# Forward pass of a mixed-layer network with conditioned mixture-of-experts blocks

A Trainium2 kernel in Tile, and a series of changes to it. Each change is traced through the code, then its result is given.

The kernel keeps 256 rows of 1024 features in `self.x` and runs its phases one after another: `phase_ab`, `phase_ffn`, `phase_ml`, `phase_ffn`, `phase_even`, `phase_moe`, `phase_odd`, `phase_moe` and `final`. Weights stream by DMA into a ring of `[128, WT]` slots; where `split` is used, each is cut into a high and a low F32R part, and TensorE sums three products in PSUM banks that ScalarE and VectorE evacuate. The conditioning columns are made on the side: `ada` loads `wada` tiles into `wa` slots, and VectorE multiplies each tile by a row of `self.cb` and sums it through `accum_out` into `adac` and `adax`. Later phases read `adac` through `adacol`, and `ctx_norm` reads `adax` directly. Waits follow from the order in which the code accesses each tile, and a slot is handed on only after all accesses to its earlier tile.

## The inputs

The reference program's inputs, by name, type and shape:

~~~text
x: float32 [1, 256, 1024]
pre_mix_g: float32 [2, 1024]
post_mix_g: float32 [2, 1024]
pre_ffn_g: float32 [2, 1024]
post_ffn_g: float32 [2, 1024]
ab_w_in: float32 [1, 1024, 2048]
ab_b_in: float32 [1, 2048]
conf_conv_w: float32 [1, 31, 512]
conf_conv_b: float32 [1, 512]
conf_ln_g: float32 [1, 512]
conf_ln_b: float32 [1, 512]
lru_conv_w: float32 [1, 4, 512]
lru_conv_b: float32 [1, 512]
lru_w_a: float32 [1, 8, 64, 64]
lru_b_a: float32 [1, 8, 64]
lru_w_x: float32 [1, 8, 64, 64]
lru_b_x: float32 [1, 8, 64]
lru_lambda: float32 [1, 512]
ab_w_out: float32 [1, 1024, 1024]
ml_w_in: float32 [1, 1024, 3088]
ml_b_in: float32 [1, 3088]
ml_head_g: float32 [1, 1024]
ml_w_out: float32 [1, 1024, 1024]
ffn_w_gate: float32 [2, 1024, 2816]
ffn_w_up: float32 [2, 1024, 2816]
ffn_w_down: float32 [2, 2816, 1024]
c_2: float32 [1, 1024]
ctx_2: float32 [1, 256, 1024]
c_ctx_2: float32 [1024]
w_ada_2: float32 [2, 1024, 6144]
b_ada_2: float32 [2, 6144]
g_norm1_2: float32 [2, 1024]
g_norm2_2: float32 [2, 1024]
g_final_2: float32 [1024]
w_in_even_2: float32 [1, 1024, 1792]
attn_sink_2: float32 [1, 8]
g_sgu_2: float32 [1, 512]
w_spatial_2: float32 [1, 8, 128, 128]
b_spatial_2: float32 [1, 8, 128]
w_out_even_2: float32 [1, 1024, 1024]
w_in_odd_2: float32 [1, 1024, 3072]
conv_w_2: float32 [1, 3, 1024]
w_out_odd_2: float32 [1, 1024, 1024]
w_router_group_2: float32 [2, 1024, 4]
b_router_group_2: float32 [2, 4]
w_router_expert_2: float32 [2, 1024, 32]
b_router_expert_2: float32 [2, 32]
w_gate_2: float32 [2, 32, 1024, 512]
w_up_2: float32 [2, 32, 1024, 512]
w_down_2: float32 [2, 32, 512, 1024]
~~~

## The kernel

This version passes the check below. Parts that the changes do not touch are left out, as marked.

~~~python
from contextlib import ExitStack, contextmanager
import numpy as np
import concourse.bass as bass
import concourse.tile as tile
from concourse import mybir
from concourse._compat import with_exitstack
from concourse.bass import ds
F32 = mybir.dt.float32
F32R = mybir.dt.float32r
U32 = mybir.dt.uint32
AF = mybir.ActivationFunctionType
ALU = mybir.AluOpType
AX = mybir.AxisListType
PSUM = bass.MemoryType.PSUM
S = 256
D = 1024
DFF = 2816
EPS = 1e-6
NEXP = 32
SLOT = 64
WT = 2048
SPB = 6
R1 = 3
ADAB = 2
# ... lines 25 to 27 left out
LAST = 4
SPO = 3
LASTO = 3
SPN = 512
FINE = 6
EARLY = 3
GK = 7
NTAP = 1
NSPL = 4
KMID = 25
KEND = 28
ADAN = 10
ADA1 = 20
ADA3 = 44
TAPS = [(3, range(i, min(i + 8, 31))) for i in range(0, 31, 8)] + [(2, range(i, i + 8)) for i in range(31 - 8 * NTAP, 31, 8)]
def chunks(w):
    f = w.shape[1]
    a = w.reshape(8, 128, f // 128, 128).transpose(2, 1, 0, 3)
    return [a[i].reshape(128, 1024) for i in range(f // 128)]
def krows(w):
    return [w[i * 128:(i + 1) * 128] for i in range(w.shape[0] // 128)]
def halves(w):
    r = []
    for h in range(2):
        for i in range(0, w.shape[0], 256):
            a = w[i:i + 256, 512 * h:512 * h + 512]
            r.append(a.reshape(2, 128, 512).transpose(1, 0, 2).reshape(128, 1024))
    return r
PCOLS = {}
_n = 0
for _name, _w in [
    ("g_mix", 16), ("g_ffn", 16), ("ab_b", 16), ("cconv_b", 4), ("cln_g", 4), ("cln_b", 4),
    ("lconv_b", 4), ("lru_ba", 4), ("lru_bx", 4), ("lam", 4), ("lconv_w", 16), ("cconv_w", 124),
    ("ml_qkb", 8), ("ml_gb", 1), ("g_n1", 16), ("g_n2", 16), ("oconv_w", 24), ("bsp", 8), ("sink", 8), ("bada", 96),
]:
    PCOLS[_name] = (_n, _w)
    _n += _w
NPC = _n
CST = {}
# ... lines 67 to 73 left out
NCST = _n
BROW = {"post_mix0": 0, "post_ffn0": 1, "post_mix1": 2, "post_ffn1": 3, "ml_vb": 4, "ml_ob": 5,
        "head_g": 6, "g_final": 7, "g_sgu": 8, "c": 9, "cctx": 10, "rb": 11}
def consts():
    f = np.float32
    c = np.zeros((128, NCST), f)
    def put(name, v):
        o, w = CST[name]
        c[:, o:o + w] = v
# ... lines 83 to 90 left out
    cols = np.tile(np.arange(64, dtype=f), 4)
# ... lines 92 to 94 left out
    put("rc", np.tile(np.cos(ang.astype(np.float64)), (2, 1)))
    put("rs", np.tile(np.sin(ang.astype(np.float64)), (2, 1)))
# ... lines 97 to 114 left out
    def bd(w):
        r = np.zeros((128, 4, 128), f)
        for h in range(8):
            o = 64 * (h % 2)
            r[o:o + 64, h // 2, o:o + 64] = w[0, h]
        return r.reshape(128, 512)
# ... lines 121 to 165 left out
    def put(name, v):
        o, w = PCOLS[name]
        pc[:, o:o + w] = v
    def col(v):
        return np.asarray(v).reshape(-1, 128).T
# ... lines 171 to 217 left out
class K:
    def __init__(self, ctx, tc, A, out):
        self.ctx, self.tc, self.A, self.out = ctx, tc, A, out
        nc = self.nc = tc.nc
        self.const = ctx.enter_context(tc.tile_pool(name="const", bufs=1))
        self.sm = ctx.enter_context(tc.tile_pool(name="sm", bufs=4))
        self.taps = {}
        c = self.const
        self.x = c.tile([128, 2, D], F32, name="x")
        for t in range(2):
            nc.sync.dma_start(self.x[:, t], A["x"][128 * t:128 * t + 128])
        self.pc = c.tile([128, NPC], F32, name="pc")
        nc.scalar.dma_start(self.pc, A["pcol"])
        self.n_cst = CST["mlmask"][0]
        self.cst = c.tile([128, self.n_cst], F32, name="cst")
        nc.scalar.dma_start(self.cst, A["cst"][:, :self.n_cst])
        self.ident = self.cs("ident")
        self.mhalf = c.tile([128, 16], F32, name="mhalf")
# ... lines 236 to 243 left out
    def splitting(self, n):
        with self.tc.tile_pool(name="sp", bufs=n) as self.sp:
            yield
    @contextmanager
    def banks(self, **n):
        with ExitStack() as es:
            for name, k in n.items():
                setattr(self, name, es.enter_context(self.tc.tile_pool(name=name, bufs=k, space=PSUM)))
            yield
    @contextmanager
    def background(self):
        p = self.tc.cur_priority
        self.tc.cur_priority = p + 1000000
        yield
        self.tc.cur_priority = p
    def ring(self, es, n, side=None):
        self.n_pool += 1
        pool = es.enter_context(self.tc.tile_pool(name=f"ring{self.n_pool}", bufs=n, **({"side": side} if side else {})))
        self.slots = [pool] * n + self.slots
        es.callback(lambda: setattr(self, "slots", [p for p in self.slots if p is not pool]))
    def slot(self):
        pool = self.slots.pop(0)
        self.slots.append(pool)
        return pool.tile([128, WT], F32, name="w")
    def cs(self, name):
        o, w = CST[name]
        if o >= self.n_cst:
            o -= self.n_cst
            return self.cst2[:, o:o + w]
        return self.cst[:, o:o + w]
    def pcol(self, name, i):
        o, w = PCOLS[name]
        return self.pc[:, o + i:o + i + 1]
    def brow(self, name, n=D):
        t = self.brp.tile([128, D], F32, name="brow")
        i = BROW[name]
        self.nc.scalar.dma_start(t[:, :n], self.A["brow"][i:i + 1, :n].to_broadcast([128, n]))
        return t
    def next_w(self):
        return self.split(self.raw_w())
    def raw_w(self):
        i = self.n_w
        self.n_w += 1
        if i % 2 == 0:
            self.cur_w = self.slot()
            self.nc.sync.dma_start(self.cur_w, self.A["wst"][i // 2])
        return self.cur_w[:, (i % 2) * 1024:(i % 2) * 1024 + 1024]
    def split(self, w):
        n = w.shape[-1]
        hi = self.sp.tile([128, n], F32R, name="hi")
        lo = self.sp.tile([128, n], F32R, name="lo")
# ... lines 295 to 302 left out
    def split_parts(self, hi, lo, w, n, step):
        for i in range(0, n, step):
            c = slice(i, i + step)
            self.nc.scalar.activation(hi[:, c], w[:, c], AF.Copy)
            self.nc.vector.tensor_sub(lo[:, c], w[:, c], hi[:, c].bitcast(F32))
    def split_to(self, hi, lo, v, eng=None):
        if eng == "v":
            self.nc.vector.tensor_copy(hi, v)
        else:
            self.nc.scalar.activation(hi, v, AF.Copy)
        return self.nc.vector.tensor_sub(lo, v, hi.bitcast(F32))
    def mm(self, *a, **k):
        self.nc.tensor.matmul(*a, **k)
    def bank(self):
        return self.ps.tile([128, 512], F32, name="ps")
    def ws(self, xT, w=None, bank=None):
        hi, lo = w or self.next_w()
        hi = hi.rearrange("p (k f) -> p k f", k=8)
        lo = lo.rearrange("p (k f) -> p k f", k=8)
        o = (bank or self.bank)()[:, :S]
        xh, xl = xT
        for k in range(8):
            self.mm(o, hi[:, k], xh[:, k], start=(k == 0), stop=False)
            self.mm(o, hi[:, k], xl[:, k], start=False, stop=False)
            self.mm(o, lo[:, k], xh[:, k], start=False, stop=(k == 7))
        return o
    def acc4(self):
        return [[self.pa.tile([128, 512], F32, name="pa") for _ in range(2)] for _ in range(2)]
    def passes(self, y):
        if len(y) == 1:
            return [(y[0], self.raw_w())]
        hi, lo = self.next_w()
        return [(y[0], hi), (y[0], lo), (y[1], hi)]
    def ts(self, acc, y, first, last):
        ps = self.passes(y)
        for t in range(2):
            self.ts_t(acc, ps, t, first, last)
    def ts_t(self, acc, ps, t, first, last):
        c = slice(t * 128, t * 128 + 128)
        for i, (lhs, rhs) in enumerate(ps):
            for h in range(2):
                self.mm(acc[t][h], lhs[:, c], rhs[:, h * 512:h * 512 + 512], start=first and i == 0,
                        stop=last and i == len(ps) - 1)
    def acc2(self):
        return [self.pa.tile([128, 512], F32, name="pa") for _ in range(2)]
    def half(self, xT, acc=None):
        acc = acc or self.acc2()
        for kp in range(4):
            w = self.next_w()
            for t in range(2):
                self.half_t(acc[t], xT, w, kp, t)
        return acc
# ... lines 355 to 362 left out
    def norm_half(self, acc, *args, **kw):
        ws = []
        def between(*xT):
            for kp in range(4):
                ws.append(self.next_w())
                self.half_t(acc[0], xT, ws[kp], kp, 0)
        xT = self.norm_T(*args, between=between, **kw)
        for kp in range(4):
            self.half_t(acc[1], xT, ws[kp], kp, 1)
        return xT
    def ts_last(self, acc, ys, finish, first=False):
        ps = [self.passes(y) for y in ys]
        n = len(ys) - 1
        for t in range(2):
            for i, p in enumerate(ps):
                self.ts_t(acc, p, t, first and i == 0, i == n)
            finish(t)
    def rstd(self, ss, n, w=1):
        nc = self.nc
        ms = self.sm.tile([128, 16], F32, name="ms")
        nc.vector.tensor_scalar(ms[:, :w], ss, 1.0 / n, EPS, op0=ALU.mult, op1=ALU.add)
        rs = self.sm.tile([128, 16], F32, name="rs")
        nc.gpsimd.tensor_tensor(rs[:, :w], ms[:, :w], self.mhalf[:, :w], op=ALU.pow)
        return rs[:, :w]
    def sumsq(self, v):
        j = self.wk.tile([128, 512], mybir.dt.bfloat16, name="junk", bufs=2)
        ss = self.sm.tile([128, 2], F32, name="ss")
        self.nc.scalar.activation(j[:, :v.shape[-1]], v, AF.Square, accum_out=ss[:, 0:1])
        return ss[:, 0:1]
    def meansq(self, hs, ss=None):
        if ss is None:
            ss = self.sm.tile([128, 2], F32, name="ss")
        for h, v in enumerate(hs):
            if v is None:
                continue
            j = self.wk.tile([128, 512], mybir.dt.bfloat16, name="junk", bufs=2)
            self.nc.scalar.activation(j, v, AF.Square, scale=1.0 / 32, accum_out=ss[:, h:h + 1])
        return ss
    def rstd2(self, ss):
        nc = self.nc
        ms = self.sm.tile([128, 1], F32, name="ms2")
        nc.vector.tensor_scalar(ms, ss[:, 0:1], ss[:, 1:2], EPS, op0=ALU.add, op1=ALU.add)
        rs = self.sm.tile([128, 1], F32, name="rs2")
        self.last_pow = nc.gpsimd.tensor_tensor(rs, ms, self.mhalf[:, 0:1], op=ALU.pow)
        return rs
    def xhalf(self, x, t):
        return [x[:, t, 0:512], x[:, t, 512:1024]]
    def norm_T(self, x, gcol, shcol=None, pool=None, xn=None, banks=None, rs=None, between=None):
        nc, tc = self.nc, self.tc
        self.fine = FINE
        hi = pool.tile([128, 8, S], F32R, name="xTh")
        lo = pool.tile([128, 8, S], F32R, name="xTl")
        if xn is None:
            xn = self.wk.tile([128, 2, D], F32, name="xn", bufs=1)
        banks = banks or [self.pa.tile([128, 512], F32, name="pa") for _ in range(4)]
        def evict(k, c):
            o = 256 * (k % 2)
            p = banks[k // 2][:, o + c.start:o + c.stop]
            if shcol is None:
                i = nc.scalar.activation(hi[:, k, c], p, AF.Copy, scale=gcol(k))
                j = nc.vector.scalar_tensor_tensor(lo[:, k, c], p, gcol(k), hi[:, k, c].bitcast(F32),
                                                   op0=ALU.mult, op1=ALU.subtract)
            else:
                v = self.wk.tile([128, S], F32, name="hm")[:, c]
                i = nc.scalar.activation(v, p, AF.Identity, scale=gcol(k), bias=shcol(k))
                j = self.split_to(hi[:, k, c], lo[:, k, c], v, "v")
            return i, j
        for t in range(2):
            c = slice(128 * t, 128 * t + 128)
            r = rs[t] if rs else self.rstd2(self.meansq(self.xhalf(x, t)))
            with ExitStack() as es:
                if between and t == 0:
                    es.enter_context(self.ahead())
                nc.vector.tensor_scalar(xn[:, t], x[:, t], r, None, op0=ALU.mult)
                for k in range(8):
                    o = 256 * (k % 2) + 128 * t
                    nc.tensor.transpose(banks[k // 2][:, o:o + 128], xn[:, t, k * 128:k * 128 + 128], self.ident)
                if between:
                    for k in range(8):
                        self.gates = evict(k, c)
            if between and t == 0:
                between(hi, lo)
        if not between:
            for k in range(8):
                i = evict(k, slice(0, S))
                if k == GK:
                    self.gates = i
        return hi, lo
    @contextmanager
    def ahead(self):
        p = self.tc.cur_priority
        self.tc.cur_priority = self.early
        yield
        self.tc.cur_priority = p
    def post(self, acc, g):
        nc = self.nc
        self.xrs, self.early = [None, None], None
        def finish(t):
            ss = self.meansq(acc[t])
            tmp = self.wk.tile([128, 2, 512], F32, name="ptmp", bufs=self.n_tmp)
# ... lines 463 to 467 left out
    def add_x(self, t, tmp, rs=None):
        nc = self.nc
        ss = self.sm.tile([128, 2], F32, name="xss")
# ... lines 471 to 478 left out
        self.early = self.early or self.tc.cur_priority
    def tap(self, name, ap):
        if name in self.taps:
            self.nc.sync.dma_start(self.taps[name], ap)
def phase_ab(self):
    nc, tc = self.nc, self.tc
    with ExitStack() as es:
        es.enter_context(self.banks(ps=4, pa=4))
        p = es.enter_context(tc.tile_pool(name="ab", bufs=1))
        w2 = es.enter_context(tc.tile_pool(name="ab2", bufs=2))
        gpost = self.brow("post_mix0")
        ones = p.tile([128, 1], F32, name="ones")
# ... lines 491 to 493 left out
        sc = p.tile([128, 8, 4], F32, name="lamt")
# ... lines 495 to 503 left out
        y = p.tile([128, 4, S + 32], F32, name="yconf")
        nc.vector.memset(y[:, :, 0:32], 0.0)
        for c in range(4):
            pg = self.ws(xT)
            sg = w2.tile([128, S], F32, name="sg")
# ... lines 509 to 511 left out
        rec = p.tile([128, 4, S + 4], F32, name="rec")
        nc.vector.memset(rec[:, :, 0:4], 0.0)
        gate = p.tile([128, 4, S], F32, name="gate")
# ... lines 515 to 522 left out
        def conv_pe(taps):
            for c, ks in taps:
                d = self.raw_w().rearrange("p (k c) -> p k c", k=8)
                for j, k in enumerate(ks):
                    self.mm(pz[c][:, :S], d[:, j], y[:, c, 2 + k:2 + k + S], start=(k == n_dve[c]), stop=(k == 30))
        conv_pe(TAPS[:1])
        lrug = self.raw_w().rearrange("p (a c f) -> p a c f", a=2, c=4)
        xr = p.tile([128, 4, S], F32, name="xr")
        r = p.tile([128, 4, S], F32, name="r")
        ii = p.tile([128, 4, S], F32, name="ii")
        for c in range(4):
# ... lines 534 to 538 left out
            for j, dst, b in ((0, r, "lru_ba"), (1, ii, "lru_bx")):
                ps = self.ps.tile([128, 512], F32, name="ps")
                self.mm(ps[:, :S], lrug[:, j, c], xr[:, c], start=True, stop=True)
                i = nc.scalar.activation(dst[:, c], ps[:, :S], AF.Sigmoid, bias=self.pcol(b, c))
        z = p.tile([128, 4, S], F32, name="z")
# ... lines 544 to 547 left out
        a = p.tile([128, 4, S], F32, name="a")
        T = rec[:, :, 4:]
# ... lines 550 to 578 left out
        ps = self.ps.tile([128, 512], F32, name="ps")
# ... lines 580 to 589 left out
        vr = self.sm.tile([128, 2], F32, name="vr")
        nc.vector.tensor_scalar(vr, pv[:, 0:2], EPS, None, op0=ALU.add)
        sd = self.sm.tile([128, 2], F32, name="sd")
# ... lines 593 to 597 left out
        for c in range(4):
            nc.vector.tensor_mul(z[:, c], z[:, c], ps[:, :S])
            nc.scalar.activation(z[:, c], z[:, c], AF.Silu, scale=self.pcol("cln_g", c), bias=self.pcol("cln_b", c))
        self.cond()
        acc = self.acc4()
        yh, yl = xT
# ... lines 604 to 607 left out
        for j in range(8 - LAST):
            self.ts(acc, ys[j], j == 0, False)
        self.ts_last(acc, ys[8 - LAST:], self.post(acc, gpost))
    self.tap("x1", self.x.rearrange("p t d -> p (t d)"))
# ... lines 612 to 625 left out
def phase_ffn(self, l, tiles):
    nc, tc = self.nc, self.tc
    with ExitStack() as es:
        es.enter_context(self.banks(pa=4, ps=4))
        p = es.enter_context(tc.tile_pool(name="ffn", bufs=1))
        w2 = es.enter_context(tc.tile_pool(name="ffn2", bufs=3))
        gpost = self.brow(f"post_ffn{l}")
        adap = es.enter_context(tc.tile_pool(name="adap", bufs=1))
        xT = self.norm_T(self.x, lambda k: self.pcol("g_ffn", 8 * l + k), pool=p, rs=self.xrs)
        acc = self.acc4()
        NC = DFF // 128
        def gate_up(c):
            g, u = self.ws2(xT, 2), None
            u = self.ws2(xT, 2)
            r = []
            for i in range(2):
                sg = w2.tile([128, S], F32, name="sg")
                nc.scalar.activation(sg, g[i], AF.Silu)
                y = w2.tile([128, S], F32, name="y")
                nc.vector.tensor_mul(y, u[i], sg)
                yh = w2.tile([128, S], F32R, name="yh", bufs=5)
                yl = w2.tile([128, S], F32R, name="yl", bufs=5)
                self.split_to(yh, yl, y)
                r.append((yh, yl))
            return r
        def down(c, ys):
            for i in range(2):
                self.ts(acc, ys[i], c + i == 0, c + i == NC - 1)
        prev = None
        for c in range(0, NC, 2):
            ys = gate_up(c)
            n = c // 2
            m = len(tiles)
            self.ada(adap, tiles[m * n // ADAN:m * (n + 1) // ADAN])
            if prev is not None and c < NC - 2:
                down(*prev)
            before, prev = prev, (c, ys)
        for i in range(4 - LAST):
            self.ts(acc, before[1][i], False, False) if i < 2 else None
        ys = (before[1] + prev[1])[4 - LAST:]
        self.ts_last(acc, ys, self.post(acc, gpost))
    self.tap(f"ffn{l}", self.x.rearrange("p t d -> p (t d)"))
def ws2(self, xT, n):
    return [self.ws(xT) for _ in range(n)]
K.phase_ffn = phase_ffn
K.ws2 = ws2
def phase_ml(self):
    nc, tc = self.nc, self.tc
    with ExitStack() as es:
        first = es.enter_context(ExitStack())
        first.enter_context(self.banks(ps=4, pn=2, pa=2))
        p = es.enter_context(tc.tile_pool(name="ml", bufs=1))
        w2 = es.enter_context(tc.tile_pool(name="ml2", bufs=2))
        vb, ob = self.brow("ml_vb"), self.brow("ml_ob")
        acc = [self.bank() for _ in range(2)]
        xT = self.norm_half(acc, self.x, lambda k: self.pcol("g_mix", 8 + k), pool=p, rs=self.xrs, banks=[q.tile([128, 512], F32, name=n) for q, n in ((self.pn, "pn"), (self.pa, "pa")) * 2])
        v = p.tile([128, 2, 8, 129], F32, name="v")
        nc.vector.memset(v[:, :, :, 128:129], 1.0)
        def values(hf, acc):
            for t in range(2):
                nc.vector.tensor_add(v[:, t, 4 * hf:4 * hf + 4, 0:128],
                                     acc[t].rearrange("p (a b) -> p a b", a=4),
                                     vb[:, 512 * hf:512 * hf + 512].rearrange("p (a b) -> p a b", a=4))
        values(0, acc)
        one = p.tile([8, 1], F32, name="one")
        nc.vector.memset(one, 1.0)
        pg = self.ws(xT)
        nd = p.tile([128, 2, 8, 129], F32, name="nd")
        gt = nd.rearrange("p t h d -> p (t h d)")[0:8, 0:5 * S].rearrange("p (i s) -> p i s", i=5)
        ig, f, l1, z, q_ = (gt[:, i] for i in range(5))
        o_, _ = PCOLS["ml_gb"]
        nc.scalar.activation(ig, pg[0:8], AF.Identity, bias=self.pc[0:8, o_:o_ + 1])
        nc.scalar.activation(f, pg[32:40], AF.Identity, bias=self.pc[32:40, o_:o_ + 1])
        q = p.tile([128, 4, S], F32, name="q")
        kz = p.tile([128, 8, S], F32, name="kz")
        with tc.issue_after(self.last_pow.ins):
            nc.gpsimd.memset(kz, 0.0)
        for c in range(4):
            ps = self.ws(xT)
            nc.scalar.activation(q[:, c], ps, AF.Identity, bias=self.pcol("ml_qkb", c))
        o2, _ = PCOLS["ml_qkb"]
        for c in range(4):
            ps = self.ws(xT)
            for j in range(2):
                r = slice(64 * j, 64 * j + 64)
                nc.scalar.activation(kz[r, 2 * c + j], ps[r], AF.Identity, bias=self.pc[r, o2 + 4 + c:o2 + 5 + c])
        nc.vector.scalar_tensor_tensor(z, f, -1.0, f, op0=ALU.mult, op1=ALU.max)
        nc.scalar.activation(z, z, AF.Exp, scale=-1.0)
        gb = p.tile([64, S], F32, name="gb")
        with tc.issue_after(self.last_pow.ins):
            nc.gpsimd.memset(gb, 0.0)
        self.log1p(l1, z, [gb[0:8], q_])
# ... lines 718 to 724 left out
        nM = p.tile([128, S], F32, name="nM")
        with tc.issue_after(self.last_pow.ins):
            nc.gpsimd.memset(nM, 0.0)
        nc.vector.tensor_scalar(nM[0:8], M, -1.0, None, op0=ALU.mult)
        values(1, self.half(xT))
        gn = p.tile([128, 2, 64], F32, name="gn")
        ps = self.ps.tile([128, 512], F32, name="ps")
# ... lines 732 to 734 left out
        en = p.tile([128, 2, 8], F32, name="en")
        nc.scalar.activation(en, gn[:, :, 32:40], AF.Exp, scale=-1.0)
        hg = self.brow("head_g")
        cT = self.ctx_norm(es.enter_context(tc.tile_pool(name="mlc", bufs=1)))
        ss = p.tile([128, 2, 8], F32, name="hss")
        f = p.tile([128, 2, 8], F32, name="f")
        mask = self.cs("mlmask")
        def norms(c):
            sm = self.sm.tile([128, 4, 2, 4], F32, name="mls", bufs=2)
# ... lines 744 to 751 left out
        for h in range(8):
# ... lines 753 to 757 left out
            e = w2.tile([128, 384], F32, name="e", bufs=3)
# ... lines 759 to 764 left out
            pn = self.pn.tile([128, 512], F32, name="pn")
            self.mm(pn[:, 0:129], e[:, 0:128], v[:, 0, h], start=True, stop=True)
            self.mm(pn[:, 129:258], e[:, 128:256], v[:, 0, h], start=True, stop=False)
            self.mm(pn[:, 129:258], e[:, 256:384], v[:, 1, h], start=False, stop=True)
            nc.scalar.activation(nd[:, :, h], pn[:, 0:258].rearrange("p (t d) -> p t d", t=2), AF.Copy)
            for t in range(2):
                j = w2.tile([128, 128], mybir.dt.bfloat16, name="hj")
                nc.scalar.activation(j, nd[:, t, h, 0:128], AF.Square, accum_out=ss[:, t, h:h + 1])
            if h == 3:
                norms(slice(0, 4))
# ... lines 775 to 788 left out
        for h in range(8):
# ... lines 790 to 796 left out
            if h < 8 - LAST:
                self.ts(acc, (yh[:, h], yl[:, h]), h == 0, False)
        self.ts_last(acc, [(yh[:, h], yl[:, h]) for h in range(8 - LAST, 8)], self.post(acc, gpost))
        self.kv(cT, 0, False, w2)
        self.n_w += 1
    self.tap("x3", self.x.rearrange("p t d -> p (t d)"))
def nat_T(self, v, yh, yl):
    nc = self.nc
    for k in range(yh.shape[1]):
        ps = self.ps.tile([128, 512], F32, name="ps")
# ... lines 807 to 809 left out
        nc.vector.tensor_sub(yl[:, k], ps[:, :S], yh[:, k].bitcast(F32))
K.phase_ml = phase_ml
K.nat_T = nat_T
SEC = {"sh1": 0, "sc1": 1, "g1": 2, "sh2": 3, "sc2": 4, "g2": 5}
def ada_setup(self):
    c = self.const
    self.adac = c.tile([128, 2, 48], F32, name="adac")
    self.adax = c.tile([128, 16], F32, name="adax")
def ada(self, p, tiles, n=3):
    nc = self.nc
    o = PCOLS["bada"][0]
    with self.background():
        cb = self.cb
        for i in tiles:
            w = p.tile([128, 2, D], F32, name="wa", bufs=n)
            nc.sync.dma_start(w, self.A["wada"][i].rearrange("p (a k) -> p a k", a=2))
            l, i = divmod(2 * i, 48)
            ctx = l == 0 and i < 16
            for a in range(2):
                self.ada_col(w[:, a], l, i + a, ctx, p.tile([128, D], mybir.dt.bfloat16, name="aj") if ctx else None)
def ada_col(self, w, l, i, ctx, junk):
    nc = self.nc
    o = PCOLS["bada"][0] + 48 * l + i
    for j, d in ((1, self.adax), (0, self.adac[:, l])):
        if j == 0 or ctx:
            nc.vector.scalar_tensor_tensor(junk if j else w, w, 1.0, self.cb[:, j], op0=ALU.mult, op1=ALU.mult,
                                           accum_out=d[:, i:i + 1])
            nc.vector.tensor_add(d[:, i:i + 1], d[:, i:i + 1], self.pc[:, o:o + 1])
def adacol(self, l, name):
    o = 8 * SEC[name]
    return self.adac[:, l, o:o + 8]
def gain(self, gname, l, sc):
    o, _ = PCOLS[gname]
    G = self.sm.tile([128, 8], F32, name="G", bufs=2)
    self.nc.vector.scalar_tensor_tensor(G, sc, 1.0, self.pc[:, o + 8 * l:o + 8 * l + 8], op0=ALU.add, op1=ALU.mult)
    return G
def bcast_cols(self, col, dst):
    for h in range(2):
        ps = self.ps.tile([128, 512], F32, name="ps")
# ... lines 849 to 853 left out
def kv(self, xT, off, rope, w2):
    nc, kc, vc = self.nc, self.kc, self.vc
    ps = self.ws(xT)
    if rope:
        t = w2.tile([128, S], F32, name="kt")
        self.rope(ps, t, w2)
    else:
        t = ps
    for g in range(2):
# ... lines 863 to 865 left out
    t = w2.tile([128, S], F32, name="vt")
# ... lines 867 to 871 left out
def ctx_setup(self, pool):
    nc = self.nc
    self.cst2 = pool.tile([128, NCST - self.n_cst], F32, name="cst2")
    nc.sync.dma_start(self.cst2, self.A["cst"][:, self.n_cst:])
    self.cb = pool.tile([128, 2, D], F32, name="cb")
    self.kc = pool.tile([128, 2, 2 * S], F32, name="kc")
    self.vc = pool.tile([128, 4, 128], F32, name="vc")
    nc.vector.memset(self.kc, 0.0)
def cond(self):
    nc = self.nc
    for j, n in ((0, "c"), (1, "cctx")):
        i = BROW[n]
        nc.sync.dma_start(self.cb[:, j], self.A["brow"][i:i + 1].to_broadcast([128, D]))
    nc.scalar.activation(self.cb, self.cb, AF.Silu)
def ctx_norm(self, cp):
    nc = self.nc
    cx = self.wk.tile([128, 2, D], F32, name="xn", bufs=1)
    nc.scalar.dma_start(cx, self.A["ctxt"].rearrange("(t p) d -> p t d", p=128))
    G = cp.tile([128, 8], F32, name="Gc")
    o, _ = PCOLS["g_n1"]
    nc.vector.scalar_tensor_tensor(G, self.adax[:, 8:16], 1.0, self.pc[:, o:o + 8], op0=ALU.add, op1=ALU.mult)
    return self.norm_T(cx, lambda k: G[:, k:k + 1], lambda k: self.adax[:, k:k + 1], pool=cp, xn=cx,
                       banks=[self.bank() for _ in range(4)])
def phase_even(self, tail):
    nc, tc = self.nc, self.tc
    with ExitStack() as outer:
        po = outer.enter_context(tc.tile_pool(name="evo", bufs=1))
        yh = po.tile([128, 8, S], F32R, name="yh")
        yl = po.tile([128, 8, S], F32R, name="yl")
        with ExitStack() as es:
            es.enter_context(self.banks(ps=4, tp=1, pv=1, pa=2))
            p = es.enter_context(tc.tile_pool(name="ev", bufs=1))
            w2 = es.enter_context(tc.tile_pool(name="ev2", bufs=2))
            self.even_body(p, w2, yh, yl)
        tail()
        with self.banks(ps=4, pa=4):
            g1 = self.brp.tile([128, D], F32, name="brow")
            self.bcast_cols(self.adacol(0, "g1"), g1)
            self.moe_setup(0, self.mset)
            acc = self.acc4()
            order = (4, 5, 6, 7, 0, 1, 2, 3)
            for j, k in enumerate(order[:8 - LAST]):
                self.ts(acc, (yh[:, k], yl[:, k]), j == 0, False)
            self.ts_last(acc, [(yh[:, k], yl[:, k]) for k in order[8 - LAST:]], self.gated_add(acc, g1))
    self.tap("mix0", self.x.rearrange("p t d -> p (t d)"))
def even_body(self, p, w2, yh, yl):
    nc = self.nc
    wsp = p.tile([128, 8, 128], F32, name="wsp")
    nc.scalar.dma_start(wsp, self.A["wsp"].rearrange("p (h i) -> p h i", h=8))
    gsgu = self.brow("g_sgu", 512)
    nsink = p.tile([128, 8], F32, name="nsink")
    o, _ = PCOLS["sink"]
    nc.vector.tensor_scalar(nsink, self.pc[:, o:o + 8], -1.0, None, op0=ALU.mult)
    G1 = self.gain("g_n1", 0, self.adacol(0, "sc1"))
    sh = self.adacol(0, "sh1")
    acc = [self.bank() for _ in range(2)]
    xT = self.norm_half(acc, self.x, lambda k: G1[:, k:k + 1], lambda k: sh[:, k:k + 1], pool=p, rs=self.xrs,
                        banks=[self.pa.tile([128, 512], F32, name="pa"), self.pa.tile([128, 512], F32, name="pa"),
                               self.tp.tile([128, 512], F32, name="tp"), self.pv.tile([128, 512], F32, name="pv")])
    for i in range(ADA3, 48):
        for a in range(2):
            w = p.tile([128, D], F32, name="wa")
            nc.sync.dma_start(w, self.A["wada"][i][:, D * a:D * a + D])
            self.ada_col(w, 1, 2 * i - 48 + a, False, None)
    ug = p.tile([128, 2, 512], F32, name="ug")
    z = p.tile([128, 2, 512], F32, name="z")
    for t in range(2):
        s = self.sm.tile([128, 4], F32, name="sgs")
        nc.scalar.activation(z[:, t], acc[t], AF.Gelu, accum_out=s[:, 0:1])
        nc.vector.tensor_scalar(s[:, 1:2], s[:, 0:1], 1.0 / 512, None, op0=ALU.mult)
        nc.vector.tensor_scalar(z[:, t], z[:, t], s[:, 1:2], None, op0=ALU.subtract)
        rs = self.rstd(self.sumsq(z[:, t]), 512)
        nc.vector.scalar_tensor_tensor(z[:, t], z[:, t], rs, gsgu[:, :512], op0=ALU.mult, op1=ALU.mult)
    self.kv(xT, S, True, w2)
    qr = p.tile([128, 4, S], F32, name="qr")
    for c in range(4):
        self.rope(self.ws(xT), qr[:, c], w2)
    for t in range(2):
        mc, mk = (slice(384, 512), self.cs("ma")) if t == 0 else (slice(256, 384), self.cs("mb"))
        for c in range(4):
            self.attend(qr[:, c, 128 * t:128 * t + 128], c, mc, mk, nsink, w2,
                        yh[:, c, 128 * t:128 * t + 128], yl[:, c, 128 * t:128 * t + 128])
    acc = self.half(xT)
    for t in range(2):
        nc.scalar.activation(ug[:, t], acc[t], AF.Gelu)
    o, _ = PCOLS["bsp"]
    for hh in range(2):
        ps = self.bank()
# ... lines 960 to 962 left out
        for i in range(4):
            h = 4 * hh + i
            u = ug[:, :, 64 * h:64 * h + 64]
            nc.vector.scalar_tensor_tensor(u, ps[:, 128 * i:128 * i + 128].rearrange("p (t c) -> p t c", t=2),
                                           self.pc[:, o + h:o + h + 1], u, op0=ALU.add, op1=ALU.mult)
    self.nat_T(ug, yh[:, 4:8], yl[:, 4:8])
def attend(self, q, c, mc, mk, nsink, w2, oh, ol):
    nc = self.nc
    st = self.sm.tile([128, 6, 2], F32, name="ast")
    P = w2.tile([128, 2, 512], F32, name="P")
    ns = nsink[:, c:8:4]
    for g in range(2):
        ps = self.bank()
        self.mm(ps, q, self.kc[:, g], start=True, stop=False)
        self.mm(ps[:, mc], self.ident, mk, start=False, stop=True)
        nc.vector.tensor_reduce(st[:, 0, g:g + 1], ps, axis=AX.X, op=ALU.max, negate=True)
        nc.vector.tensor_scalar(st[:, 1, g:g + 1], st[:, 0, g:g + 1], 0.125, ns[:, g:g + 1],
# ... lines 980 to 988 left out
    PT = w2.tile([128, 2, 4, 128], F32, name="PT")
    for g in range(2):
        pt = self.tp.tile([128, 512], F32, name="tp")
        for kb in range(4):
            nc.tensor.transpose(pt[:, 128 * kb:128 * kb + 128], P[:, g, 128 * kb:128 * kb + 128], self.ident)
        if g:
            nc.vector.tensor_copy(PT[:, g], pt.rearrange("p (k q) -> p k q", k=4))
        else:
            nc.scalar.activation(PT[:, g], pt.rearrange("p (k q) -> p k q", k=4), AF.Copy)
    po = self.pv.tile([128, 512], F32, name="pv")
# ... lines 999 to 1005 left out
def gated_add(self, acc, g):
    nc = self.nc
    self.xrs, self.early = [None, None], None
    def finish(t):
        tmp = self.wk.tile([128, 2, 512], F32, name="ptmp", bufs=self.n_tmp)
        for h in range(2):
            nc.vector.tensor_mul(tmp[:, h], acc[t][h], g[:, 512 * h:512 * h + 512])
        self.add_x(t, tmp)
    return finish
def rope(self, ps, out, pool):
    nc = self.nc
    t = pool.tile([128, S], F32, name="rt")
    nc.scalar.activation(t, ps, AF.Copy)
    pp = self.ps.tile([128, 512], F32, name="ps")
    self.mm(pp[:, :S], self.cs("perm"), t, start=True, stop=True)
    u = pool.tile([128, S], F32, name="ru")
# ... lines 1022 to 1024 left out
def phase_odd(self):
    nc, tc = self.nc, self.tc
    with ExitStack() as es:
        es.enter_context(self.banks(pa=4, ps=4))
        p = es.enter_context(tc.tile_pool(name="od", bufs=1))
        w2 = es.enter_context(tc.tile_pool(name="od2", bufs=2))
        G1 = self.gain("g_n1", 1, self.adacol(1, "sc1"))
        sh = self.adacol(1, "sh1")
        xT = self.norm_T(self.x, lambda k: G1[:, k:k + 1], lambda k: sh[:, k:k + 1], pool=p, rs=self.xrs)
        ring = p.tile([128, 2, S + 2], F32, name="yc")
        nc.vector.memset(ring[:, :, 0:1], 0.0)
        nc.vector.memset(ring[:, :, S + 1:S + 2], 0.0)
        yh = p.tile([128, 8, S], F32R, name="yh")
        yl = p.tile([128, 8, S], F32R, name="yl")
        for c in range(8):
            cg = self.ws(xT)
            t = w2.tile([128, S], F32, name="cg")
# ... lines 1042 to 1045 left out
            v = w2.tile([128, S], F32, name="cv")
# ... lines 1047 to 1053 left out
        g1 = self.brp.tile([128, D], F32, name="brow")
        self.bcast_cols(self.adacol(1, "g1"), g1)
        self.moe_setup(1, self.mset)
        acc = self.acc4()
        for k in range(8 - LASTO):
            self.ts(acc, (yh[:, k], yl[:, k]), k == 0, False)
        self.ts_last(acc, [(yh[:, k], yl[:, k]) for k in range(8 - LASTO, 8)], self.gated_add(acc, g1))
    self.tap("mix1", self.x.rearrange("p t d -> p (t d)"))
for _f in (ada_setup, ada, ada_col, adacol, gain, bcast_cols, kv, ctx_setup, cond, ctx_norm, phase_even, even_body, attend, gated_add, rope, phase_odd):
    setattr(K, _f.__name__, _f)
I32 = mybir.dt.int32
def moe_setup(self, l, p):
    nc = self.nc
    G2 = p.tile([128, 8], F32, name="G2")
    o, _ = PCOLS["g_n2"]
    nc.vector.scalar_tensor_tensor(G2, self.adacol(l, "sc2"), 1.0, self.pc[:, o + 8 * l:o + 8 * l + 8],
                                   op0=ALU.add, op1=ALU.mult)
    sh = self.adacol(l, "sh2")
    wr = p.tile([128, 8, 36], F32, name="wr")
    nc.sync.dma_start(wr, self.A["wr"][l].rearrange("p (k e) -> p k e", k=8))
    rb = p.tile([128, 36], F32, name="rb")
    i = BROW["rb"]
    nc.sync.dma_start(rb, self.A["brow"][i:i + 1, 64 * l:64 * l + 36].to_broadcast([128, 36]))
    wrG = p.tile([128, 8, 128], F32, name="wrG")
    nc.gpsimd.memset(wrG, 0.0)
    ps = self.bank()
    for k in range(8):
        nc.vector.tensor_scalar(wrG[:, k, 0:36], wr[:, k], G2[:, k:k + 1], None, op0=ALU.mult)
        self.mm(ps[:, 0:36], sh[:, k:k + 1].to_broadcast([128, 128]), wr[:, k], start=(k == 0), stop=(k == 7))
    nc.vector.tensor_add(rb, rb, ps[:, 0:36])
    g2 = p.tile([128, D], F32, name="g2")
    self.bcast_cols(self.adacol(l, "g2"), g2)
    self.router = G2, sh, wrG, rb, g2
def route(self, l, p, w2):
    nc = self.nc
    G2, sh, wrG, rb, _ = self.router
    xh = p.tile([128, 2, D], F32R, name="xnh")
    xl = p.tile([128, 2, D], F32R, name="xnl")
    L = p.tile([128, 2, 36], F32, name="L")
    raw = self.wk.tile([128, 2, D], F32, name="xn", bufs=1)
    for t in range(2):
        for h in range(2):
# ... lines 1096 to 1099 left out
            if h == 0:
                nc.vector.tensor_copy(raw[:, t, 0:512], ps)
            else:
                nc.scalar.activation(raw[:, t, 512:], ps, AF.Copy)
    rs = [None, None]
    for t in range(2):
        rs[t] = self.xrs[t]
        pl = self.pa.tile([128, 512], F32, name="pa")
# ... lines 1108 to 1118 left out
    sm = p.tile([128, 16, 2], F32, name="rsm")
    q4 = p.tile([128, 4, 2, 4], F32, name="rq4")
    def b4(v):
        return v.unsqueeze(2).to_broadcast([128, 2, 4])
    def b32(v):
        return v.unsqueeze(2).to_broadcast([128, 2, 32])
# ... lines 1125 to 1134 left out
    em = p.tile([128, 2, 32], F32, name="em")
    nc.vector.tensor_add(em.rearrange("p t (g e) -> p t g e", g=4), el.rearrange("p t (g e) -> p t g e", g=4),
                         q4[:, 3].unsqueeze(3).to_broadcast([128, 2, 4, 8]))
    top = p.tile([128, 2, 8], F32, name="top")
    ti = p.tile([128, 2, 8], U32, name="ti")
# ... lines 1140 to 1142 left out
    tf = p.tile([128, 2, 2], F32, name="tf")
# ... lines 1144 to 1150 left out
    A = p.tile([128, 2, 32], F32, name="As")
    A1 = w2.tile([128, 2, 32], F32, name="A1")
    W = p.tile([128, 2, 32], F32, name="Wt")
# ... lines 1154 to 1161 left out
    pos = p.tile([128, 2, 32], F32, name="pos")
    one = p.tile([128, 1], F32, name="one1")
    nc.vector.memset(one, 1.0)
    pp = [self.ps.tile([128, 512], F32, name="ps") for _ in range(2)]
# ... lines 1166 to 1170 left out
    mx = w2.tile([128, 1], F32, name="mx")
    nc.vector.tensor_reduce(mx, pos, axis=AX.XY, op=ALU.max)
    pm = self.ps.tile([128, 512], F32, name="ps")
    nc.tensor.transpose(pm[0:1, 0:128], mx, self.ident)
    m1 = w2.tile([1, 1], F32, name="m1")
    nc.vector.tensor_reduce(m1, pm[0:1, 0:128], axis=AX.X, op=ALU.max)
    fl = p.tile([1, 1], I32, name="flag")
    nc.vector.tensor_scalar(fl, m1, float(SLOT) + 0.5, None, op0=ALU.is_ge)
    return xh, xl, pos, W, fl
def overflow(self, l, p, w2, xh, xl, pos, W, fl):
# ... lines 1181 to 1183 left out
    with tc.If(flag):
        wv = p.tile([128, 2, 32], F32, name="wov")
# ... lines 1186 to 1188 left out
        for h in range(2):
            hk = w2.tile([128, 4, S], F32, name="y")
            for k in range(4):
                c = 512 * h + 128 * k
                xn = w2.tile([128, 2, 128], F32, name="PTm")
# ... lines 1194 to 1203 left out
        with tc.For_i(0, NEXP, 1) as e:
            wc = w2.tile([128, 2], F32, name="wc")
# ... lines 1206 to 1208 left out
            for nm in ("wg", "wu"):
                ps = [self.ps.tile([128, 512], F32, name="ps") for _ in range(2)]
                for q in range(2):
                    w = p.tile([128, 4, 512], F32, name="XT", bufs=2)
# ... lines 1213 to 1219 left out
            hT = [w2.tile([128, 4, 128], F32, name="hT") for _ in range(2)]
            for t in range(2):
                hid = w2.tile([128, 512], F32, name="hid")
                nc.scalar.activation(hid, gu[0][t], AF.Silu)
                nc.vector.tensor_mul(hid, hid, gu[1][t])
                pt = self.ps.tile([128, 512], F32, name="ps")
# ... lines 1226 to 1229 left out
            for q in range(2):
                w = p.tile([128, 2, 1024], F32, name="XT", bufs=2)
# ... lines 1232 to 1238 left out
            for t in range(2):
                for h in range(2):
                    c = slice(512 * h, 512 * h + 512)
                    tmp = self.wk.tile([128, 2, 512], F32, name="ptmp", bufs=self.n_tmp)[:, 0]
# ... lines 1243 to 1256 left out
def prefetch(self, l, n):
    for _ in range(n):
        self.ready.append(self.load_expert(l, self.n_load))
        self.n_load += 1
def expert_pair(self, l):
    while len(self.ready) < 4:
        self.prefetch(l, 1)
    w, self.ready = self.ready[:4], self.ready[4:]
    return [w[0::2], w[1::2]]
def phase_moe(self, l):
    nc, tc = self.nc, self.tc
    with ExitStack() as es:
        es.enter_context(self.banks(ps=4, pa=4) if l == 0 else self.banks(pa=4, ps=4))
        p = es.enter_context(tc.tile_pool(name="moe", bufs=1))
        w2 = es.enter_context(tc.tile_pool(name="moe2", bufs=2))
# ... lines 1272 to 1277 left out
        GE = 4
        for g in range(NEXP // GE):
            e0 = GE * g
            P = w2.tile([128, 2, GE, SLOT], F32R, name="P")
            Pw = w2.tile([128, 2, GE, SLOT], F32, name="Pw")
# ... lines 1283 to 1288 left out
            XT = p.tile([128, 8, GE * SLOT], F32, name="XT", bufs=2)
            for k in range(8):
                ps = self.ps.tile([128, 512], F32, name="ps")
# ... lines 1292 to 1301 left out
            for pr in range(GE // 2):
                es_ = (e0 + 2 * pr, e0 + 2 * pr + 1)
                gu = []
                for _ in range(2):
                    wt = self.expert_pair(l)
                    ps = self.ps.tile([128, 512], F32, name="ps")
# ... lines 1308 to 1314 left out
                hid = w2.tile([128, 512], F32, name="hid")
                nc.scalar.activation(hid, gu[0], AF.Silu)
                nc.vector.tensor_mul(hid, hid, gu[1])
                pt = self.ps.tile([128, 512], F32, name="ps")
                for k in range(4):
                    nc.tensor.transpose(pt[:, 128 * k:128 * k + 128], hid[:, 128 * k:128 * k + 128], self.ident)
                hT = w2.tile([128, 4, 128], F32, name="hT")
                nc.scalar.activation(hT, pt.rearrange("p (k s) -> p k s", k=4), AF.Copy)
                wt = self.expert_pair(l)
                py = [self.pa.tile([128, 512], F32, name="pa") for _ in range(2)]
# ... lines 1325 to 1331 left out
                y = w2.tile([128, D], F32, name="y")
# ... lines 1333 to 1335 left out
                pt = self.ps.tile([128, 512], F32, name="ps")
# ... lines 1337 to 1339 left out
                PT = w2.tile([128, 2, 128], F32, name="PTm")
# ... lines 1341 to 1344 left out
            if e0 + GE < NEXP:
                self.combine(pts, ys, g2, False)
    self.tap(f"moe{l}", self.x.rearrange("p t d -> p (t d)"))
def combine(self, pts, ys, g2, last):
    nc = self.nc
    self.xrs, self.early = [None, None], None
    for t in range(2):
        tmp = self.wk.tile([128, 2, 512], F32, name="ptmp", bufs=self.n_tmp)
        for h in range(2):
            c = slice(512 * h, 512 * h + 512)
            po = self.pa.tile([128, 512], F32, name="pa")
            n = len(ys)
            for i in range(n):
                self.mm(po, pts[i][:, t], ys[i][:, c], start=(i == 0), stop=(i == n - 1))
# ... lines 1359 to 1363 left out
def final(self):
    nc = self.nc
    g = self.brow("g_final")
    for t in range(2):
        rs = self.xrs[t]
        o = self.wk.tile([128, D], F32, name="xn", bufs=1)
        nc.vector.scalar_tensor_tensor(o, self.x[:, t], rs, g, op0=ALU.mult, op1=ALU.mult)
        nc.sync.dma_start(self.out[128 * t:128 * t + 128], o)
for _f in (moe_setup, combine, load_expert, prefetch, expert_pair, route, overflow, phase_moe, final):
    setattr(K, _f.__name__, _f)
@with_exitstack
def kernel_body(ctx: ExitStack, tc: tile.TileContext, A, out: bass.AP):
    k = K(ctx, tc, A, out)
    k.ada_setup()
    with ExitStack() as right:
        with ExitStack() as first:
            k.n_tmp = 2
            k.wk = first.enter_context(tc.tile_pool(name="wk", bufs=2))
            k.brp = first.enter_context(tc.tile_pool(name="brp", bufs=2))
            first.enter_context(k.splitting(SPB))
            k.ctx_setup(first.enter_context(tc.tile_pool(name="kvp", bufs=1)))
            k.ring(first, R1)
            k.phase_ab()
            k.phase_ffn(0, range(0, ADA1))
            k.phase_ml()
            k.phase_ffn(1, range(ADA1, ADA3))
            def tail():
                k.mset = right.enter_context(tc.tile_pool(name="mset", bufs=1, side="right"))
                old, k.slots = k.slots, []
                k.ring(right, R2A, "right")
                k.prefetch(0, R2A)
                k.slots2, k.slots = k.slots, old
            k.phase_even(tail)
        k.slots = k.slots2
        k.ring(right, R2B, "right")
        k.prefetch(0, R2B)
        k.n_tmp = 1
        k.wk = ctx.enter_context(tc.tile_pool(name="wk2", bufs=1))
        k.brp = ctx.enter_context(tc.tile_pool(name="brp2", bufs=1))
        k.phase_moe(0)
        with k.splitting(SPO):
            k.phase_odd()
        k.n_load = 0
        k.prefetch(1, R2A + R2B)
        k.phase_moe(1)
        with k.banks(ps=1):
            k.final()
_OUT = ((1, S, D), "float32")
def kernel(**inputs):
    import concourse.bacc as _bacc
    from concourse.bass_utils import run_bass_kernel_spmd as _run
    nc = _bacc.Bacc("TRN2", target_bir_lowering=False, num_devices=1)
    arrays, A = {}, {}
    for name, a in host_layout(inputs).items():
        arrays[f"in_{name}_dram"] = a
        A[name] = nc.dram_tensor(f"in_{name}_dram", a.shape, mybir.dt.from_np(a.dtype), kind="ExternalInput").ap()
    out = nc.dram_tensor("out_0_dram", _OUT[0], mybir.dt.from_np(np.dtype(_OUT[1])), kind="ExternalOutput").ap()
    with tile.TileContext(nc) as tc:
        kernel_body(tc, A, out[0])
    r = _run(nc, [arrays], core_ids=[0])
    return r.results[0]["out_0_dram"]
~~~

## The check

Each version is built for the chip and then run in the instruction-level simulator with its race detector on. The run must end, and the outputs must be finite and agree with the reference within bounds. A version can fail by a data race (a PSUM bank conflict among them), a semaphore race, a deadlock, NaN or inf, wrong values, a read of memory that it has not written, or a refusal by the build. The simulator fills memory that was never written with NaN and refuses most reads of bytes that still belong to an earlier tile. Tile gives a tile its slot at its first write; tiles of one tag take their slots in the order in which the code first writes them, while other ready work may be reordered; a deadlock over slots is found when the kernel is built.

## Change 1, to the kernel above

This one passes the check and is taken as given; a later change starts from it.

~~~diff
--- before.py
+++ after.py
@@ -36,9 +36,8 @@
 NSPL = 4
 KMID = 25
 KEND = 28
-ADAN = 10
 ADA1 = 20
-ADA3 = 44
+ADA2 = 24
 TAPS = [(3, range(i, min(i + 8, 31))) for i in range(0, 31, 8)] + [(2, range(i, i + 8)) for i in range(31 - 8 * NTAP, 31, 8)]
 def chunks(w):
     f = w.shape[1]
@@ -632,6 +631,7 @@
         gpost = self.brow(f"post_ffn{l}")
         adap = es.enter_context(tc.tile_pool(name="adap", bufs=1))
         xT = self.norm_T(self.x, lambda k: self.pcol("g_ffn", 8 * l + k), pool=p, rs=self.xrs)
+        self.ada(adap, tiles, 3)
         acc = self.acc4()
         NC = DFF // 128
         def gate_up(c):
@@ -654,9 +654,6 @@
         prev = None
         for c in range(0, NC, 2):
             ys = gate_up(c)
-            n = c // 2
-            m = len(tiles)
-            self.ada(adap, tiles[m * n // ADAN:m * (n + 1) // ADAN])
             if prev is not None and c < NC - 2:
                 down(*prev)
             before, prev = prev, (c, ys)
@@ -669,7 +666,7 @@
     return [self.ws(xT) for _ in range(n)]
 K.phase_ffn = phase_ffn
 K.ws2 = ws2
-def phase_ml(self):
+def phase_ml(self, tiles):
     nc, tc = self.nc, self.tc
     with ExitStack() as es:
         first = es.enter_context(ExitStack())
@@ -689,6 +686,8 @@
         values(0, acc)
         one = p.tile([8, 1], F32, name="one")
         nc.vector.memset(one, 1.0)
+        adap = es.enter_context(ExitStack())
+        ap = adap.enter_context(tc.tile_pool(name="adap", bufs=1)) if tiles else None
         pg = self.ws(xT)
         nd = p.tile([128, 2, 8, 129], F32, name="nd")
         gt = nd.rearrange("p t h d -> p (t h d)")[0:8, 0:5 * S].rearrange("p (i s) -> p i s", i=5)
@@ -703,12 +702,15 @@
         for c in range(4):
             ps = self.ws(xT)
             nc.scalar.activation(q[:, c], ps, AF.Identity, bias=self.pcol("ml_qkb", c))
+        n = len(tiles) // 2
+        self.ada(ap, tiles[:n], ahead=0)
         o2, _ = PCOLS["ml_qkb"]
         for c in range(4):
             ps = self.ws(xT)
             for j in range(2):
                 r = slice(64 * j, 64 * j + 64)
                 nc.scalar.activation(kz[r, 2 * c + j], ps[r], AF.Identity, bias=self.pc[r, o2 + 4 + c:o2 + 5 + c])
+        self.ada(ap, tiles[n:], ahead=0)
         nc.vector.scalar_tensor_tensor(z, f, -1.0, f, op0=ALU.mult, op1=ALU.max)
         nc.scalar.activation(z, z, AF.Exp, scale=-1.0)
         gb = p.tile([64, S], F32, name="gb")
@@ -735,6 +737,7 @@
         en = p.tile([128, 2, 8], F32, name="en")
         nc.scalar.activation(en, gn[:, :, 32:40], AF.Exp, scale=-1.0)
         hg = self.brow("head_g")
+        adap.close()
         cT = self.ctx_norm(es.enter_context(tc.tile_pool(name="mlc", bufs=1)))
         ss = p.tile([128, 2, 8], F32, name="hss")
         f = p.tile([128, 2, 8], F32, name="f")
@@ -815,26 +818,22 @@
     c = self.const
     self.adac = c.tile([128, 2, 48], F32, name="adac")
     self.adax = c.tile([128, 16], F32, name="adax")
-def ada(self, p, tiles, n=3):
+def ada(self, p, tiles, n=2, ahead=1):
     nc = self.nc
     o = PCOLS["bada"][0]
-    with self.background():
+    with self.background() if ahead else ExitStack():
         cb = self.cb
         for i in tiles:
             w = p.tile([128, 2, D], F32, name="wa", bufs=n)
             nc.sync.dma_start(w, self.A["wada"][i].rearrange("p (a k) -> p a k", a=2))
             l, i = divmod(2 * i, 48)
-            ctx = l == 0 and i < 16
-            for a in range(2):
-                self.ada_col(w[:, a], l, i + a, ctx, p.tile([128, D], mybir.dt.bfloat16, name="aj") if ctx else None)
-def ada_col(self, w, l, i, ctx, junk):
-    nc = self.nc
-    o = PCOLS["bada"][0] + 48 * l + i
-    for j, d in ((1, self.adax), (0, self.adac[:, l])):
-        if j == 0 or ctx:
-            nc.vector.scalar_tensor_tensor(junk if j else w, w, 1.0, self.cb[:, j], op0=ALU.mult, op1=ALU.mult,
-                                           accum_out=d[:, i:i + 1])
-            nc.vector.tensor_add(d[:, i:i + 1], d[:, i:i + 1], self.pc[:, o:o + 1])
+            junk = p.tile([128, D], mybir.dt.bfloat16, name="aj")
+            for j, d in ((0, self.adac[:, l]), (1, self.adax)):
+                if j == 0 or (l == 0 and i < 16):
+                    for a in range(2):
+                        nc.vector.scalar_tensor_tensor(junk, w[:, a], 1.0, cb[:, j], op0=ALU.mult, op1=ALU.mult,
+                                                       accum_out=d[:, i + a:i + a + 1])
+                    nc.vector.tensor_add(d[:, i:i + 2], d[:, i:i + 2], self.pc[:, o + 48 * l + i:o + 48 * l + i + 2])
 def adacol(self, l, name):
     o = 8 * SEC[name]
     return self.adac[:, l, o:o + 8]
@@ -928,11 +927,6 @@
     xT = self.norm_half(acc, self.x, lambda k: G1[:, k:k + 1], lambda k: sh[:, k:k + 1], pool=p, rs=self.xrs,
                         banks=[self.pa.tile([128, 512], F32, name="pa"), self.pa.tile([128, 512], F32, name="pa"),
                                self.tp.tile([128, 512], F32, name="tp"), self.pv.tile([128, 512], F32, name="pv")])
-    for i in range(ADA3, 48):
-        for a in range(2):
-            w = p.tile([128, D], F32, name="wa")
-            nc.sync.dma_start(w, self.A["wada"][i][:, D * a:D * a + D])
-            self.ada_col(w, 1, 2 * i - 48 + a, False, None)
     ug = p.tile([128, 2, 512], F32, name="ug")
     z = p.tile([128, 2, 512], F32, name="z")
     for t in range(2):
@@ -1059,7 +1053,7 @@
             self.ts(acc, (yh[:, k], yl[:, k]), k == 0, False)
         self.ts_last(acc, [(yh[:, k], yl[:, k]) for k in range(8 - LASTO, 8)], self.gated_add(acc, g1))
     self.tap("mix1", self.x.rearrange("p t d -> p (t d)"))
-for _f in (ada_setup, ada, ada_col, adacol, gain, bcast_cols, kv, ctx_setup, cond, ctx_norm, phase_even, even_body, attend, gated_add, rope, phase_odd):
+for _f in (ada_setup, ada, adacol, gain, bcast_cols, kv, ctx_setup, cond, ctx_norm, phase_even, even_body, attend, gated_add, rope, phase_odd):
     setattr(K, _f.__name__, _f)
 I32 = mybir.dt.int32
 def moe_setup(self, l, p):
@@ -1385,8 +1379,8 @@
             k.ring(first, R1)
             k.phase_ab()
             k.phase_ffn(0, range(0, ADA1))
-            k.phase_ml()
-            k.phase_ffn(1, range(ADA1, ADA3))
+            k.phase_ml(range(ADA1, ADA2))
+            k.phase_ffn(1, range(ADA2, 48))
             def tail():
                 k.mset = right.enter_context(tc.tile_pool(name="mset", bufs=1, side="right"))
                 old, k.slots = k.slots, []
~~~

## Change 2, to the kernel above

~~~diff
--- before.py
+++ after.py
@@ -37,8 +37,11 @@
 KMID = 25
 KEND = 28
 ADAN = 10
-ADA1 = 20
-ADA3 = 44
+ADABG = 1
+ADA1 = 22
+ADA2 = 22
+ADA3 = 46
+ADAO = 1
 TAPS = [(3, range(i, min(i + 8, 31))) for i in range(0, 31, 8)] + [(2, range(i, i + 8)) for i in range(31 - 8 * NTAP, 31, 8)]
 def chunks(w):
     f = w.shape[1]
~~~

The change raises `ADA1` to 22 and `ADA3` to 46, shifting which `wada` tiles each phase handles, and adds the constants `ADABG`, `ADA2` and `ADAO`. Two things are to be checked: whether the two `phase_ffn` ranges and the `even_body` loop together write every column of `adac` before it is read, and whether the new `ADAN` slices can be scheduled over the `wa` and `aj` slots.

Tile `i` fills columns `2 * i` and `2 * i + 1`, counted over both layers. `range(0, ADA1)` is now tiles 0 to 21: layer-0 columns 0 to 43, with `adax` from tiles 0 to 7. `range(ADA1, ADA3)` is tiles 22 to 45: layer-0 columns 44 to 47 and layer-1 columns 0 to 43. In `even_body`, `2 * i - 48 + a` for tiles 46 and 47 gives layer-1 columns 44 to 47. Layer-0 columns 40 to 47 are `g2`, read by `self.moe_setup(0, self.mset)` after the second `phase_ffn`; layer 1 is read from `phase_odd` on. All 96 columns precede their readers.

In `phase_ffn`, `n` runs from 0 to 10. For `m` = 22 the bounds are 0, 2, 4, 6, 8, 11, 13, 15, 17, 19, 22; neighbouring slices share a bound, and `n` = 10 is empty. For `m` = 24 they end at 24 likewise. Once the three slots are held, a new `wa` tile waits for the readers of an earlier tile, which need their load, `cb` and products earlier in the code. No wait points forward.

Verdict: it passes the check.

Result: the version passed the check.

## Change 3, to the kernel above

~~~diff
--- before.py
+++ after.py
@@ -815,10 +815,10 @@
     c = self.const
     self.adac = c.tile([128, 2, 48], F32, name="adac")
     self.adax = c.tile([128, 16], F32, name="adax")
-def ada(self, p, tiles, n=3):
+def ada(self, p, tiles, n=2, ahead=1):
     nc = self.nc
     o = PCOLS["bada"][0]
-    with self.background():
+    with self.background() if ahead else ExitStack():
         cb = self.cb
         for i in tiles:
             w = p.tile([128, 2, D], F32, name="wa", bufs=n)
~~~

The change lowers the default `bufs` of the `wa` tag in `ada` from three to two and adds an `ahead` argument that selects between `background()` and an empty `ExitStack`. Two things are to be checked: whether the `wa` loads and their readers can be ordered over two slots without deadlock or early overwrite, and whether both `phase_ffn` calls still run under `background()`.

`phase_ffn` calls `self.ada(adap, tiles[m * n // ADAN:m * (n + 1) // ADAN])`, so `wa` now has two 8 KiB slots, 16 KiB in place of 24. Each `wa` tile is written by one DMA and then used by `ada_col`: four products for tiles 0 to 7, two for the others. Once both slots are held, the next load waits until all products of the earlier tile whose slot it takes are done, so nothing is overwritten early. The products of tile `k` need its own load, `self.cb` and, for `ctx`, the single `aj` slot, freed by the `j == 1` product before; with `ctx`, the `j == 0` product, which overwrites `w`, comes after the `j == 1` product that reads it. Each wait names something earlier in code order, so 20 and then 24 tiles pass through two slots without a circle. The `wa` in `even_body` is a tag of pool `ev` and keeps its own slot.

In both runs of `phase_ffn` the call of `ada` passes only the pool and the tiles. `ahead` therefore stays 1, and `self.background() if ahead else ExitStack()` yields `background()`, which adds 1000000 to `cur_priority` and restores it afterwards. The tile ranges and column indices are as in the kernel above.

Verdict: it passes the check.

Result: the version passed the check.

## Change 4, on top of change 1

~~~diff
--- before.py
+++ after.py
@@ -702,15 +702,12 @@
         for c in range(4):
             ps = self.ws(xT)
             nc.scalar.activation(q[:, c], ps, AF.Identity, bias=self.pcol("ml_qkb", c))
-        n = len(tiles) // 2
-        self.ada(ap, tiles[:n], ahead=0)
         o2, _ = PCOLS["ml_qkb"]
         for c in range(4):
             ps = self.ws(xT)
             for j in range(2):
                 r = slice(64 * j, 64 * j + 64)
                 nc.scalar.activation(kz[r, 2 * c + j], ps[r], AF.Identity, bias=self.pc[r, o2 + 4 + c:o2 + 5 + c])
-        self.ada(ap, tiles[n:], ahead=0)
         nc.vector.scalar_tensor_tensor(z, f, -1.0, f, op0=ALU.mult, op1=ALU.max)
         nc.scalar.activation(z, z, AF.Exp, scale=-1.0)
         gb = p.tile([64, S], F32, name="gb")
~~~

The change removes both `self.ada(ap, ...)` calls from `phase_ml`, leaving its `tiles` argument and its `adap` pool in place. Two things are to be checked: whether the `adap` pool can be opened and closed with no tile taken from it, and whether every column of `adac[:, 0]` that `moe_setup` reads through `adacol` has been written by some `ada` call.

`tiles` is `range(ADA1, ADA2)`, tiles 20 to 23 and not empty, so `tc.tile_pool(name="adap", bufs=1)` is still opened. A tile gets its slot at its first write; with no tile taken from `ap`, the pool has no slot to give and no reader to wait for. `adap.close()` then closes it before `mlc` opens, as in the version it starts from. The empty pool does no harm.

`phase_ffn(0, range(0, ADA1))` covers tiles 0 to 19, which fill columns 0 to 39 of `adac[:, 0]`. `phase_ffn(1, range(ADA2, 48))` begins at tile 24, where `divmod(48, 48)` is layer 1, column 0. The removed calls were the writers for tiles 20 to 23, hence for layer-0 columns 40 to 47.

In `moe_setup(0, ...)`, `sc2` is columns 32 to 39 and `sh2` is 24 to 31, both written. Then `self.bcast_cols(self.adacol(l, "g2"), g2)` takes `8 * SEC["g2"]` = 40, columns 40 to 47. These eight columns of `adac` are consumed without ever having been written.

Verdict: it reads memory that it has not written, or goes out of bounds.

Result: the version read memory that it had not written, or went out of bounds.

~~~text
RuntimeError: Attempt to read data for sbuf tensor adac_70 (id: 10) accessed memory that's uninitialized
~~~

## Change 5, to the kernel above

~~~diff
--- before.py
+++ after.py
@@ -928,11 +928,6 @@
     xT = self.norm_half(acc, self.x, lambda k: G1[:, k:k + 1], lambda k: sh[:, k:k + 1], pool=p, rs=self.xrs,
                         banks=[self.pa.tile([128, 512], F32, name="pa"), self.pa.tile([128, 512], F32, name="pa"),
                                self.tp.tile([128, 512], F32, name="tp"), self.pv.tile([128, 512], F32, name="pv")])
-    for i in range(ADA3, 48):
-        for a in range(2):
-            w = p.tile([128, D], F32, name="wa")
-            nc.sync.dma_start(w, self.A["wada"][i][:, D * a:D * a + D])
-            self.ada_col(w, 1, 2 * i - 48 + a, False, None)
     ug = p.tile([128, 2, 512], F32, name="ug")
     z = p.tile([128, 2, 512], F32, name="z")
     for t in range(2):
@@ -1030,6 +1025,7 @@
         w2 = es.enter_context(tc.tile_pool(name="od2", bufs=2))
         G1 = self.gain("g_n1", 1, self.adacol(1, "sc1"))
         sh = self.adacol(1, "sh1")
+        adap = es.enter_context(tc.tile_pool(name="adap", bufs=1)) if ADA3 < 48 else None
         xT = self.norm_T(self.x, lambda k: G1[:, k:k + 1], lambda k: sh[:, k:k + 1], pool=p, rs=self.xrs)
         ring = p.tile([128, 2, S + 2], F32, name="yc")
         nc.vector.memset(ring[:, :, 0:1], 0.0)
~~~

The change removes from `even_body` the loop over `range(ADA3, 48)` that loads `wa` and calls `ada_col`, and opens an `adap` pool in `phase_odd`. Two things are to be checked: whether the `adap` pool fits and closes in order beside `od` and `od2`, and whether every column of `adac[:, 1]` that `phase_odd` and `moe_setup` read has been written before.

`ADA3 < 48` is 44 < 48, so `phase_odd` opens `adap` on `es` after `od` and `od2`. `es` unwinds last in, first out, so `adap` closes before the other two. A tile gets its slot at its first write, and no tile is taken from this pool, so it claims no slot and leaves nothing to release. That place holds.

`phase_ffn(1, range(ADA1, ADA3))` ends with tile 43, whose columns are `2 * 43 - 48` = 38 and 39 of `adac[:, 1]`. The removed loop handled tiles 44 to 47, and its `2 * i - 48 + a` gave columns 40 to 47. Layer 0 stays complete through tiles 0 to 23, so `moe_setup(0, ...)` reads only written columns.

In `phase_odd`, `sh1`, `sc1` and `g1` are columns 0 to 23 of layer 1, all written. `self.moe_setup(1, self.mset)` reads `sh2` and `sc2`, columns 24 to 39, also written. Its `self.bcast_cols(self.adacol(l, "g2"), g2)` starts at 8 * 5 = 40 and takes columns 40 to 47 of `adac[:, 1]`, which have lost their writer.

Verdict: it reads memory that it has not written, or goes out of bounds.

Result: the version read memory that it had not written, or went out of bounds.

~~~text
RuntimeError: Attempt to read data for sbuf tensor adac_70 (id: 10) accessed memory that's uninitialized
~~~
